# A change to a kernel

A Trainium2 kernel in Tile. Each change is traced through the code before it is run; then its result is given, and at the end why.

## The inputs

From the reference program:

~~~python
D_MODEL = 1024
BATCH = 1
SEQ = 256
DEPTH = 2
GRID_W = 64
CTX_LEN = 256
NORM_EPS = 1e-6
MLA_HEADS = 8
MLA_Q_RANK = 256
MLA_KV_RANK = 128
MLA_NOPE = 64
MLA_ROPE = 32
MLA_V = 64
MLA_WIDTH = MLA_HEADS * MLA_V
ROPE_BASE = 10000.0
Q_BLOCK = 128
POOL_WINDOWS = (2, 4, 8, 16)
POOL_WIDTH = 512
POOL_GROUP = POOL_WIDTH // len(POOL_WINDOWS)
GLA_HEADS = 4
GLA_DK = 64
GLA_DV = 128
GLA_KW = GLA_HEADS * GLA_DK
GLA_WIDTH = GLA_HEADS * GLA_DV
GLA_GATE_RANK = 16
GLA_TAU = 16.0
GLA_CHUNK = 64
N_BRANCH = 3
IN_NAMES = ('mla_q', 'mla_kv', 'mla_kr', 'mla_gate', 'pool_x', 'pool_gate',
            'gla_q', 'gla_k', 'gla_v', 'gla_af', 'gla_ab', 'gla_gate', 'merge')
IN_SIZES = (MLA_Q_RANK, MLA_KV_RANK, MLA_ROPE, MLA_WIDTH, POOL_WIDTH, POOL_WIDTH,
            GLA_KW, GLA_KW, GLA_WIDTH, GLA_GATE_RANK, GLA_GATE_RANK, GLA_WIDTH, N_BRANCH * D_MODEL)
D_IN = sum(IN_SIZES)
DEPTH_2 = 1
RWKV_WIDTH = D_MODEL // 2
RWKV_HEAD = 64
DECAY_RANK = 64
AAA_RANK = 64
def setup_inputs(seed=0):
    out = dict(first_inputs(seed))
    for name, value in second_inputs(seed + 1).items():
        if name != "x":
            out[name + "_2"] = value
    return out
def setup_inputs(seed=0):
    import zlib
    import numpy as np
    out = dict(_drawn_inputs(seed))
    spreads = {}
    factors = {'mla_q_norm': 8.0,
     'mla_kv_norm': 4.345,
     'gla_af_b': 3.654,
     'gla_ab_b': 3.695,
     'b_gate_2': 8.0,
     'rwkv_w2_2': 8.0,
     'rwkv_lnx_b_2': 4.798,
     's5_a_re_2': 200.0,
     's5_b_glu_2': 8.0,
     'ffn_conv_b_2': 3.582,
     's5_a_im_2': 36.768,
     's5_b_re_2': 50.632,
     's5_b_im_2': 51.384,
     's5_c_re_2': 50.936,
     's5_c_im_2': 50.888,
     's5_log_step_2': 39.232}
    for name, (base, spread) in spreads.items():
        noise = np.random.default_rng([zlib.crc32(name.encode()), seed]).standard_normal(out[name].shape)
        drawn = base * np.exp(spread * noise) if base else spread * noise
        out[name] = jnp.asarray(drawn.astype(out[name].dtype))
    for name, factor in factors.items():
        out[name] = (out[name] * factor).astype(out[name].dtype)
    return out
~~~

## The kernel

This version passes the check below. Parts that the changes do not touch are left out, as marked.

~~~python
from collections import deque
from contextlib import ExitStack
import numpy as np
import concourse.bass as bass
import concourse.tile as tile
from concourse import mybir
F32 = mybir.dt.float32
F32R = mybir.dt.float32r
I32 = mybir.dt.int32
U8 = mybir.dt.uint8
AF = mybir.ActivationFunctionType
ALU = mybir.AluOpType
AX = mybir.AxisListType.X
P = 128
# ... lines 15 to 99 left out
CH = 64
def _constants2():
# ... lines 102 to 105 left out
    tt = i % CH
    up = (tt[:, None] < t[None]).astype(np.float32)
# ... lines 108 to 139 left out
def host_unit(inp, key):
    kind = key[0]
    if kind == "mod":
        _, l, ch, half = key
        w = inp["mod_w"][l][half * 512:(half + 1) * 512, ch * 512:(ch + 1) * 512]
        return np.ascontiguousarray(w.reshape(4, P, 512).transpose(1, 0, 2)).reshape(P, UNIT)
    if kind == "win":
        _, l, a, b = key
        w = inp["w_in"][l]
        return _fill([_w_tile(_win_cols(w, *t), slice(None)) for t in (a, b) if t])
    if kind == "glav":
        _, l, half = key
# ... lines 152 to 163 left out
    if kind == "br":
        _, l, b, j = key
        w = inp[("w_branch_mla", "w_branch_pool", "w_branch_gla")[b]][l]
        return _fill([_w_tile(w, slice(P * i, P * (i + 1))) for i in range(j, j + 4)])
    if kind == "wo":
        _, l, j = key
# ... lines 170 to 215 left out
def block2_vectors(inp):
    g = lambda n: np.asarray(inp[n + "_2"])[0]
    v = Layout()
    for a, n in (("mpre", "norm_mix_pre"), ("mpost", "norm_mix_post"), ("fpre", "norm_ffn_pre"),
# ... lines 220 to 242 left out
class Col:
    def __init__(self, ap, slot, state):
        self.ap, self.slot, self.state = ap, slot, state
class Arena:
    def __init__(self, pool, n):
        self.pool, self.n = pool, n
        self.free = deque(range(n))
        self.slot, self.halves = {}, deque()
        self.low, self.count = n, 0
    def get(self, dt=F32):
        i = self.free.popleft()
        self.low = min(self.low, len(self.free))
        t = self.pool.tile([P, 512], dt, tag=f"s{i}", name=f"s{i}_{self.count}")
        self.count += 1
        self.slot[id(t)] = (i, t)
        return t
    def put(self, *ts):
        for t in ts:
            self.free.append(self.slot.pop(id(t))[0])
    def cols(self, n):
        if n == 512:
            t = self.get()
            return Col(t, t, None)
        if not self.halves:
            t = self.get()
            self.halves += [Col(t[:, 0:256], t, 0), Col(t[:, 256:512], t, 1)]
        return self.halves.popleft()
    def drop(self, *cs):
        for c in cs:
            if c.state is None:
                self.put(c.slot)
                continue
            mate = next((m for m in self.halves if m.slot is c.slot), None)
            if mate is not None:
                self.halves.remove(mate)
                self.put(c.slot)
            else:
                self.halves.append(c)
class B:
    def __init__(self, tc, ap, lay, ctx):
        self.tc, self.nc, self.ap, self.lay = tc, tc.nc, ap, lay
        self.order = []
        e = ctx.enter_context
        self.cp = e(tc.tile_pool(name="cp", bufs=1))
# ... lines 287 to 289 left out
        self.sm = e(tc.tile_pool(name="sm", bufs=4))
# ... lines 291 to 293 left out
        self.pmm = e(tc.tile_pool(name="pmm", bufs=4, space=bass.MemoryType.PSUM))
        self.pa = e(tc.tile_pool(name="pa", bufs=2, space=bass.MemoryType.PSUM))
        self.pb = e(tc.tile_pool(name="pb", bufs=2, space=bass.MemoryType.PSUM))
        self.S = Arena(e(tc.tile_pool(name="ar", bufs=1)), NSLOT)
        self.nlo, self.lo_every = 0, 4
# ... lines 299 to 303 left out
        self.vecs, self.mod = {}, {}
# ... lines 305 to 317 left out
    def _v(self, key, name, i):
        o, n = self.lay[key].at[name]
        t = self.vecs[key]
        return t[:, o:o + n] if i is None else t[:, o + i:o + i + 1]
    def unit(self, key):
        i = len(self.order)
        self.order.append(key)
        t = self.raw.tile([P, UNIT], F32, tag="raw", name=f"raw{i}")
        self.nc.sync.dma_start(t, self.ap["wts"][i])
        return t
    def unit_slots(self, key, n=4):
        i = len(self.order)
        self.order.append(key)
        ts = [self.S.get() for _ in range(n)]
# ... lines 332 to 342 stand in the diff
    def split_act(self, hi, lo, src):
        self.nc.scalar.copy(hi, src)
        self.nc.vector.tensor_sub(lo, src, hi)
    def mm3(self, ps, w, xs, cols, off=0, m=P, start=True, stop=True):
        hi, lo = w
        n, last = 0, 3 * len(xs) - 1
        for k, (xh, xl) in enumerate(xs):
            a, b = hi[:, off + k * m:off + (k + 1) * m], lo[:, off + k * m:off + (k + 1) * m]
            for u, v in ((a, xh), (a, xl), (b, xh)):
                self.nc.tensor.matmul(ps, u, v[:, cols], start=start and n == 0, stop=stop and n == last)
                n += 1
    def after(self, ts, value):
        c = self.sm.tile([P, 1], F32, tag="after", name="after")
        for i, t in enumerate(ts):
# ... lines 357 to 360 left out
    def token_sums(self, ps, c0, *accs, f=None):
        n = accs[0].shape[-1] // P
        f = self.ones[:, 0:1] if f is None else f
        for t in range(n):
            for i, a in enumerate(accs):
# ... lines 366 to 368 left out
    def bcast(self, r, n, pool):
        pb = pool.tile([P, 512], F32, tag="p", name="ps_rb")
        for i in range(n):
            self.nc.tensor.transpose(pb[:, i * P:(i + 1) * P], r[:, i:i + 1].broadcast_to((P, P)), self.ident)
        return pb
# ... lines 374 to 378 left out
        ps = pool.tile([P, 512], F32, tag="p", name="ps_ss")
        n = self.token_sums(ps, 0, acc)
        return self.bcast(self.rstd_cols(ps[:, :n], n, dim), n, pool)
    def rsqrt(self, m, n):
# ... lines 383 to 385 left out
        u = self.sm.tile([P, 16], F32, tag="u", name="u")[:, :n]
        nc.vector.tensor_scalar(r.bitcast(I32), m.bitcast(I32), -0.5, 1597463007.0, ALU.mult, ALU.add)
        nc.vector.tensor_mul(t, r, r)
        nc.vector.tensor_mul(t, t, m)
        nc.vector.scalar_tensor_tensor(r, t, -3.0, r, ALU.add, ALU.mult)
        nc.vector.tensor_mul(t, r, r)
# ... lines 392 to 398 stand in the diff
        n = ps.shape[-1]
        k = len(st["out"])
        if k == 0:
            st["acc"] = [S.cols(n) for _ in range(3 if nxt else 1)]
        terms = [S.cols(n) if k else a for a in st["acc"]]
        nc.scalar.activation(terms[0].ap, ps, AF.Square)
        o_ = S.cols(n)
        for i in range(n // 256):
            c = slice(256 * i, 256 * i + 256)
            if k == 7:
                nc.vector.tensor_scalar(o_.ap[:, c], ps[:, c], gain(k, i), None, ALU.mult)
            else:
                nc.scalar.mul(o_.ap[:, c], ps[:, c], gain(k, i))
        if nxt:
            for i in range(n // 256):
                c = slice(256 * i, 256 * i + 256)
                nc.vector.tensor_mul(terms[1].ap[:, c], o_.ap[:, c], xs[i][k])
            nc.scalar.activation(terms[2].ap, o_.ap, AF.Square)
        if k == 7:
            st["last"] = terms
        elif k:
            for e, a, t in zip((nc.vector, nc.gpsimd, nc.gpsimd), st["acc"], terms):
                e.tensor_add(a.ap, a.ap, t.ap)
            S.drop(*terms)
        st["out"].append(o_)
    def boundary(self, st, A, n, nxt=True):
        nc = self.nc
        sums = [(a.ap, t.ap) for a, t in zip(st["acc"], st["last"])]
        ps = self.pa.tile([P, 512], F32, tag="p", name="ps_ss")
        self.token_sums(ps, 0, *sums[0], f=self.c("mean"))
        m = self.sm.tile([P, 16], F32, tag="m", name="m")[:, :n]
        nc.vector.tensor_scalar(m, ps[:, :n], EPS, None, ALU.add)
        r = self.rsqrt(m, n)
        pr = self.bcast(r, n, self.pa)
        if not nxt:
            self.S.drop(*st["acc"], *st["last"])
            return pr, None, None
        ps = self.pb.tile([P, 512], F32, tag="p", name="ps_ss")
        self.token_sums(ps, 0, *sums[1], f=self.c("mean2"))
        self.token_sums(ps, n, *sums[2], f=self.c("mean"))
        self.S.drop(*st["acc"], *st["last"])
        t = self.sm.tile([P, 16], F32, tag="bt", name="bt")[:, :n]
        new = self.sm.tile([P, 16], F32, tag="bA", name="bA")[:, :n]
        nc.vector.tensor_mul(t, r, ps[:, n:2 * n])
        nc.vector.tensor_add(t, t, ps[:, :n])
        nc.vector.tensor_mul(t, t, r)
        nc.vector.tensor_add(new, A, t)
        pr2 = self.bcast(self.rsqrt(new, n), n, self.pb)
        return pr, pr2, new
def weave(chain, nc_, filler, nf):
    done = i = 0
    for _ in chain:
        i += 1
        while done * nc_ < i * nf and next(filler, 1) is None:
            done += 1
    for _ in filler:
        done += 1
    LOG.append(("weave", i, done))
def mix(a, c):
    for _ in a:
        next(c, None)
        yield
    for _ in c:
        yield
def mod_chunk(b, l, ch):
    nc = b.nc
    v = b.vec(f"l{l}")
    if l not in b.mod:
        b.mod[l] = [b.cp.tile([P, 8, 2], F32, name=f"{n}{l}") for n in ("shift", "G", "GP")]
    out = b.mod[l][ch // 2][:, 4 * (ch % 2):4 * (ch % 2) + 4]
    ps = b.pmm.tile([P, 512], F32, tag="p", name="pmod")
    for half in range(2):
        w = b.unit(("mod", l, ch, half))
# ... lines 472 to 475 left out
    nc.scalar.copy(t, ps)
    for q in range(4):
        nc.tensor.matmul(ps[:, 2 * q:2 * q + 2], t[:, q * P:(q + 1) * P], b.c("sel2"), start=True, stop=True)
    b.S.put(t)
    col = lambda n, o: v(n)[:, o:o + 4].unsqueeze(2).broadcast_to((P, 4, 2))
    nc.vector.tensor_tensor(out, ps[:, :8].rearrange("p (a c) -> p a c", c=2), col("modb", 4 * ch), ALU.add)
    if ch // 2 == 1:
        nc.vector.tensor_scalar(out, out, 1.0, None, ALU.add)
# ... lines 484 to 514 stand in the diff
    ALLC, XC = slice(0, 512), slice(256, 512)
    QC = ALLC if full else XC
    seqs = (0, 1) if full else (1,)
    q0 = 0 if full else 256
    NQ = 512 - q0
    v = b.vec(f"l{l}")
    if st is None:
        for ch in (0, 2):
            mod_chunk(b, l, ch)
        load_x(b, xs)
        ps = b.pa.tile([P, 512], F32, tag="p", name="ps_ss")
        for s_ in range(2):
            acc, t = S.cols(256), S.cols(256)
            for k in range(8):
                nc.scalar.activation((t if k else acc).ap, xs[s_][k], AF.Square)
                if k:
                    nc.vector.tensor_add(acc.ap, acc.ap, t.ap)
            b.token_sums(ps, 2 * s_, acc.ap, f=b.c("mean"))
            S.drop(acc, t)
        A = b.sm.tile([P, 16], F32, tag="bA", name="bA")[:, :4]
        nc.vector.tensor_scalar(A, ps[:, :4], EPS, None, ALU.add)
# ... lines 536 to 565 stand in the diff
        return ps
    def win_pair(a, c, cols_a, cols_c):
        u = b.unit(("win", l, a, c))
        for i, (tt, cols) in enumerate(((a, cols_a), (c, cols_c))):
            w = b.split(u[:, i * 1024:(i + 1) * 1024], 1024)
            yield column(w, f"z{l}_{tt[0]}{tt[1]}", cols)
    def win2(name, t, cols):
        return win_pair((name, t), (name, t + 1), cols, cols)
    misc = S.get()
    nc.scalar.copy(misc, pss[0])
    zkv, skv = S.get(), S.get()
    nc.scalar.activation(zkv, pss[1], AF.Identity, bias=b.c("zero"), scale=v("kvn", 0))
    nc.scalar.activation(skv, pss[1], AF.Square)
# ... lines 579 to 588 stand in the diff
        nc.scalar.activation(a[:, QC], ps[:, QC], AF.Identity, bias=b.c("zero"), scale=v("qn", i))
        nc.scalar.activation(s[:, QC], ps[:, QC], AF.Square)
        zq.append(a)
        sq.append(s)
    uq = b.unit_slots(("uq", l))
    ukv = b.unit_slots(("ukv", l))
    poolw = ukv[3]
    def mla_prep():
# ... lines 597 to 600 left out
        nc.vector.tensor_add(sq[0][:, QC], sq[0][:, QC], sq[1][:, QC])
        rq = b.rstd(sq[0][:, QC], 256, b.pb)
        qtab = S.get()
        nc.vector.tensor_mul(qtab[:, QC], b.c("rope")[:, QC], rq[:, :512 - q0])
# ... lines 605 to 608 left out
        ps = b.pa.tile([P, 512], F32, tag="p", name="pkr")
# ... lines 610 to 612 left out
        nc.scalar.copy(kr, ps)
        vt = []
        for t in range(4):
# ... lines 616 to 618 left out
            nc.scalar.copy(s, ps)
# ... lines 620 to 623 left out
    def head_scores(hd, qtab, kr):
        ps = b.pa.tile([P, 512], F32, tag="p", name="pq")
        for k in range(2):
            o = (hd % 2) * 256 + k * P
            nc.tensor.matmul(ps[:, QC], uq[hd // 2][:, o:o + P], zq[k][:, QC], start=k == 0, stop=k == 1)
        qh = S.get()
        nc.vector.tensor_mul(qh[:, QC], ps[:, QC], qtab[:, QC])
        ps = b.pa.tile([P, 512], F32, tag="p", name="pk")
# ... lines 632 to 640 left out
        pr = {}
        for sq_ in seqs:
            nk = 512 if sq_ else 256
            for qt in range(2):
# ... lines 645 to 650 left out
                p = S.cols(nk)
                nc.scalar.activation(p.ap, ps[:, :nk], AF.Exp, bias=mx[:, 0:1], scale=MLA_SCALE, accum_out=mx[:, 1:2])
                nc.vector.reciprocal(mx[:, 1:2], mx[:, 1:2])
                nc.vector.tensor_scalar(p.ap, p.ap, mx[:, 1:2], None, ALU.mult)
                pr[sq_, qt] = p
        S.put(qh, kh)
        return pr
    def head_values(hd, pr, vt, py):
        rows = slice(64 * (hd % 2), 64 * (hd % 2) + 64)
        for sq_ in seqs:
            nk = 512 if sq_ else 256
            for kp in range(nk // 256):
                ps = b.pa.tile([P, 512], F32, tag="p", name="ptr")
                for kk in range(2):
                    for qt in range(2):
                        o = (2 * kp + kk) * P
                        nc.tensor.transpose(ps[:, kk * 256 + qt * P:kk * 256 + (qt + 1) * P],
                                            pr[sq_, qt].ap[:, o:o + P], b.ident)
                pt = S.get()
                nc.scalar.copy(pt, ps)
# ... lines 671 to 675 left out
            S.drop(pr[sq_, 0], pr[sq_, 1])
    def silu2(ps):
        g = S.cols(NQ)
        nc.scalar.activation(g.ap, ps[:, QC], AF.Tanh, scale=0.5)
        nc.vector.scalar_tensor_tensor(g.ap, g.ap, 1.0, ps[:, QC], ALU.add, ALU.mult)
        return g
    def finish(y):
        hi, lo = S.get(F32R), S.get(F32R)
        b.split_act(hi[:, QC], lo[:, QC], y.ap)
        S.drop(y)
        return hi, lo
    ymla, mgate = [], []
    def mla_gates():
        for p2 in range(2):
            for ps in win2("mla_gate", 2 * p2, QC):
                mgate.append(silu2(ps))
                yield
    def mla_chain():
# ... lines 694 to 696 left out
        py = None
        def values(hd, pr):
            nonlocal py
            if hd % 2 == 0:
                py = b.pb.tile([P, 512], F32, tag="p", name="py")
            head_values(hd, pr, vt, py)
            if hd % 2:
                g = mgate[hd // 2]
                nc.vector.scalar_tensor_tensor(g.ap, py[:, QC], 0.5, g.ap, ALU.mult, ALU.mult)
                ymla.append(finish(g))
        for hd in range(8):
            pr = head_scores(hd, qtab, kr)
# ... lines 709 to 743 left out
        nc.vector.tensor_scalar(psh, v("ps"), 0.5, None, ALU.mult)
# ... lines 745 to 779 left out
    def gla_cols():
        for ps in win2("gla_q", 0, QC):
# ... lines 782 to 785 left out
        gv.extend(S.get() for _ in range(4))
        for half in range(2):
            u = b.unit(("glav", l, half))
            ws = [b.split(u[:, i * 1024:(i + 1) * 1024], 1024) for i in range(2)]
            for t in range(4):
# ... lines 791 to 799 left out
                nc.scalar.copy(gv[t][:, half * 256:half * 256 + 256], ps[:, :256])
                if t % 2:
                    yield
    def gla_decay():
# ... lines 804 to 815 left out
        for e in es:
            nc.scalar.activation(e, e, AF.Ln, bias=one)
        for e, a in zip(es, la):
# ... lines 819 to 821 left out
    def gla_head(hd):
        rows = slice(64 * (hd % 2), 64 * (hd % 2) + 64)
        qs, ks = q2[hd // 2], k2[hd // 2]
        U, Rr = la[hd], S.get()
        tot = b.sm.tile([P, 2], F32, tag="tot", name="tot")
        for s_ in range(2):
            c = slice(256 * s_, 256 * s_ + 256)
# ... lines 829 to 833 left out
        nc.scalar.copy(R3[:, :, 1:256], U3[:, :, 0:255])
        nc.vector.tensor_copy(U[64:128], Rr[64:128])
        yield
        bias = b.sm.tile([P, 2], F32, tag="bias", name="bias")
        nc.vector.tensor_mul(bias[:, 0:1], tot[:, 0:1], b.c("sgn")[:, 1:2])
        nc.vector.tensor_mul(bias[:, 1:2], tot[:, 1:2], b.c("sgn")[:, 3:4])
        ek = S.get()
        nc.scalar.activation(ek[:, 0:256], U[:, 0:256], AF.Exp, bias=bias[:, 0:1], scale=b.c("sgn")[:, 0:1])
        nc.scalar.activation(ek[:, 256:512], U[:, 256:512], AF.Exp, bias=bias[:, 1:2], scale=b.c("sgn")[:, 2:3])
        for d in range(2):
            o = slice(64 * d, 64 * d + 64)
            eng = nc.gpsimd if o == rows else nc.vector
            eng.tensor_mul(ek[o, 0:256], ek[o, 0:256], ks[rows, 0:256])
            eng.tensor_mul(ek[o, 256:512], ek[o, 256:512], qs[rows, 256:512])
        ps = b.pb.tile([P, 512], F32, tag="p", name="pst")
        for t in range(2):
            nc.tensor.transpose(ps[:, t * P:(t + 1) * P], ek[:, t * P:(t + 1) * P], b.ident)
        nc.scalar.copy(ek[:, 0:256], ps[:, 0:256])
        for t in range(2):
            nc.tensor.matmul(ps[:, 256:384], ek[:, t * P:(t + 1) * P], gv[t][:, hd * P:(hd + 1) * P],
                             start=t == 0, stop=t == 1)
        nc.scalar.copy(ek[:, 0:P], ps[:, 256:384])
        yield
        A, Ao = S.get(), S.get()
        pd = b.pb.tile([P, 512], F32, tag="p", name="pd")
        tiles = [t for t in range(4) if t // 2 in seqs]
        lo = tiles[0] * P
# ... lines 861 to 863 left out
        nc.scalar.mul(A[:, lo:], pd[:, lo:], 2.0)
# ... lines 865 to 867 left out
        for lv in range(8):
# ... lines 869 to 877 left out
            Z, K_ = b.zb[b.nz % 3], b.kz[b.nz % 3]
# ... lines 879 to 886 left out
            ps = b.pb.tile([P, 512], F32, tag="p", name="plv")
# ... lines 888 to 891 left out
            if lv < 7:
                mk = b.mask[:, lv * P:(lv + 1) * P].unsqueeze(1).broadcast_to((P, n // P, P))
                nc.vector.copy_predicated(A[:, lo:].rearrange("p (t i) -> p t i", i=P), mk,
                                          ps[:, lo:].rearrange("p (t i) -> p t i", i=P))
            else:
                nc.scalar.copy(Ao[:, lo:], ps[:, lo:])
            yield
        po = b.pb.tile([P, 512], F32, tag="p", name="po")
        for t in tiles:
            c = slice(t * P, (t + 1) * P)
            hv = slice(hd * P, (hd + 1) * P)
            nc.tensor.matmul(po[:, c], gv[t][:, hv], A[:, c], start=True, stop=False)
            nc.tensor.matmul(po[:, c], gv[t ^ 1][:, hv], Ao[:, c], start=False, stop=t < 2)
            if t >= 2:
                nc.tensor.matmul(po[:, c], ek[:, 0:P], ek[:, c], start=False, stop=True)
        S.put(A, Ao, U, Rr, ek)
        o_, s_ = S.cols(NQ), S.cols(NQ)
        nc.scalar.activation(s_.ap, po[:, QC], AF.Square)
        nc.scalar.mul(o_.ap, po[:, QC], v("gn", 0))
        r_ = b.rstd(s_.ap, P, b.pb)
        nc.vector.tensor_mul(o_.ap, o_.ap, r_[:, :NQ])
        S.drop(s_)
        yield
        return o_
# ... lines 916 to 927 stand in the diff
                o_ = outs[2 * p2 + i]
                nc.vector.scalar_tensor_tensor(g.ap, o_.ap, 0.5, g.ap, ALU.mult, ALU.mult)
                S.drop(o_)
                ygla.append(g)
    def cat(*gens):
        for g in gens:
# ... lines 934 to 941 left out
    if full:
        masks()
    def mods():
        for ll, ch in [(l, 4), (l, 5)] + [(1, ch) for ch in (0, 2, 1, 3) if full]:
            mod_chunk(b, ll, ch)
            yield
    weave(mla_chain(), 20, cat(mla_gates(), mods(), gla_cols()), 16 if full else 12)
    weave(gla_chain(), 48, cat(merge(0, ymla), pooling(), merge(1, ypool)), 24)
    if full:
        b.lo_every = 1 << 30
        weave(s5_prepare(b), 19, merge(2, ygla), 8)
        b.lo_every = 4
    else:
        for _ in merge(2, ygla):
            pass
    for t in h:
        S.put(*t)
    merged = []
    for j in range(8):
        hi, lo = S.get(F32R), S.get(F32R)
        nc.scalar.mul(hi[:, QC], mg[j].ap, 0.5)
        nc.vector.scalar_tensor_tensor(lo[:, QC], mg[j].ap, 0.5, hi[:, QC], ALU.mult, ALU.subtract)
# ... lines 964 to 982 stand in the diff
        xs[s_] = []
        for k2 in range(4):
            t = b.slot[s_][k2]
            b.nc.sync.dma_start(t, b.ap["xc"][s_, k2])
            xs[s_] += [t[:, 0:256], t[:, 256:512]]
def first_block(b):
    nc = b.nc
    th = b.S.get()
    tv = th[:, :256].rearrange("p (k c) -> p k c", c=32)
    nc.sync.dma_start(b.sc, b.ap["cc"])
    nc.scalar.activation(tv, b.sc, AF.Tanh, scale=0.5)
# ... lines 994 to 1009 stand in the diff
    nc = b.nc
    t = lambda nm: b.sm.tile([P, 16], F32, tag=nm, name=nm)[:, :n]
    k, r, p, x0 = t("ex_k"), t("ex_r"), t("ex_p"), t("ex_x")
    ki = b.sm.tile([P, 16], I32, tag="ex_i", name="ex_i")[:, :n]
    nc.vector.tensor_scalar(x0, x, -87.0, 88.0, ALU.max, ALU.min)
    nc.vector.tensor_scalar(k, x0, 1.4426950408889634, MAGIC, ALU.mult, ALU.add)
# ... lines 1016 to 1027 left out
def s5_prepare(b):
    v = b.vec("b2")
    nc, S = b.nc, b.S
# ... lines 1031 to 1062 left out
    for t in (sn, cs):
        nc.scalar.activation(t, t, AF.Sin, bias=zero, scale=6.283184)
# ... lines 1065 to 1085 left out
    tt = [S.get() for _ in range(2)]
# ... lines 1087 to 1091 left out
    nc.vector.tensor_tensor(w3(tt[0]), w3(cci), kib, ALU.mult)
    nc.vector.tensor_sub(cre, cre, tt[0])
    nc.vector.tensor_tensor(w3(cimn), w3(ccr), kib, ALU.mult)
    nc.vector.tensor_tensor(w3(tt[1]), w3(cci), krb, ALU.mult)
    nc.vector.tensor_add(cimn, cimn, tt[1])
    nc.vector.tensor_scalar(cimn, cimn, -1.0, None, ALU.mult)
    cren = tt[0]
    nc.vector.tensor_scalar(cren, cre, -1.0, None, ALU.mult)
    S.put(tt[1], ccr, cci)
    b.s5 = {"rho": rho, "w": [], "tab": []}
    for i, t in enumerate((cre, cren, cimn)):
# ... lines 1103 to 1108 left out
    ring = [(S.get(), S.get()) for _ in range(2)]
# ... lines 1110 to 1127 left out
def second_block(b, xs, st, A):
    nc = b.nc
    X = xs[1]
    C = slice(0, 256)
    S = b.S
    v = b.vec("b2")
    def pairs(h):
        return [(a, c) for a, c, _ in h]
    def halves():
        r_ = S.get(F32R)
        return r_[:, 0:256], r_[:, 256:512], r_
    def column(w, name):
        ps = b.pmm.tile([P, 512], F32, tag="p", name=name)
        b.mm3(ps[:, C], w, hp, C)
        return ps
    def win(*ts):
        u = b.unit(("win2", *ts))
# ... lines 1145 to 1168 stand in the diff
    def c2(name, i=0, n=None):
        o, w = lay.at[name]
        n = w if n is None else n
        o += i
        s_ = o // 512
        assert (o + n - 1) // 512 == s_, name
        return cslots[s_][:, o - s_ * 512:o - s_ * 512 + n]
# ... lines 1176 to 1180 left out
    for o_, n in ((hw0, "w0"), (ha0, "a0"), (ka2, "ka"), (hbg, "bg"), (hbglu, "bglu")):
        nc.vector.tensor_scalar(o_, v(n), 0.5, None, ALU.mult)
    nc.vector.tensor_scalar(oka, v("ka"), -0.5, 1.0, ALU.mult, ALU.add)
    def shifted(i, ps):
        t = S.cols(256)
# ... lines 1186 to 1189 left out
    def s5_chain():
        sbr, sbi = b.unit_slots(("s5b",), 2)
        s5w = [S.get() for _ in range(3)]
        for i, t in enumerate(s5w):
# ... lines 1194 to 1196 left out
        for i in range(16):
            tab = S.get()
            nc.sync.dma_start(tab, b.s5["tab"][i])
            if i % 4 == 0:
                py = b.pmm.tile([P, 512], F32, tag="p", name="py5")
            rows = slice(32 * (i % 4), 32 * (i % 4) + 32)
            bc = slice((i // 4) * P, (i // 4 + 1) * P)
            ps = b.pmm.tile([P, 512], F32, tag="p", name="bu")
# ... lines 1205 to 1221 left out
            for n, (w_, x_) in enumerate(((cre, t1[:, 0:256]), (cren, t1[:, 256:512]), (cimn, t2[:, 0:256]),
# ... lines 1223 to 1238 left out
        for q in range(4):
            w = b.split(wg[:, q * 512:(q + 1) * 512], 512)
            ps = b.pmm.tile([P, 512], F32, tag="p", name="glu")
            b.mm3(ps[:, C], w, pairs(ysp), C)
            th = S.cols(256)
            nc.scalar.activation(th.ap, ps[:, C], AF.Tanh, bias=hbglu[:, q:q + 1], scale=0.5)
# ... lines 1245 to 1249 left out
            S.drop(th)
            o5.append((hi, lo, r_))
        S.drop(*us)
        S.put(*[t[2] for t in ysp])
    p = {t: shifted(t, ps) for t, ps in zip(order[:3], pss)}
    p[order[3]] = shifted(order[3], column(b.split(rest, 1024), "y"))
    for i in range(4, 14, 2):
        for t, ps in zip(order[i:i + 2], win(*order[i:i + 2])):
            p[t] = shifted(t, ps)
    us = []
    def s5_cols():
        for i in range(0, 4, 2):
            for ps in win(14 + i, 15 + i):
                t = S.cols(256)
                nc.scalar.copy(t.ap, ps[:, C])
# ... lines 1265 to 1267 left out
    def rwkv_chain():
# ... lines 1269 to 1275 left out
        for q in range(4):
            kk_, sq = S.cols(256), S.cols(256)
# ... lines 1278 to 1282 left out
            S.drop(sq)
# ... lines 1284 to 1347 left out
        for nm, src in (("b", BT), ("k", KT), ("v", VT)):
# ... lines 1349 to 1357 left out
        G = {}
# ... lines 1359 to 1418 left out
        for Lm, _, X_ in Ys:
# ... lines 1420 to 1437 left out
        for c in range(4):
# ... lines 1439 to 1465 left out
            for hd in range(8):
# ... lines 1467 to 1470 left out
                nc.tensor.matmul(pyo[rows, qc], U[rr, hc], G[hd][rr, g0:g0 + CH], start=False, stop=True)
            yc = lambda q: ys[q].ap[:, t0:t0 + CH]
            for q in range(4):
                nc.scalar.copy(yc(q), pyo[:, q * 64:q * 64 + 64])
# ... lines 1475 to 1491 left out
        S.put(M, *W, *Ys, *[G[i] for i in range(8)], *AR, *tok.values())
        nk = b.pa.tile([P, 512], F32, tag="p", name="nk2")
        for q in range(4):
            ps = b.pb.tile([P, 512], F32, tag="p", name="pmean")
            nc.tensor.matmul(ps[:, C], c2("bmean"), ys[q].ap, start=True, stop=True)
            nc.vector.tensor_sub(ys[q].ap, ys[q].ap, ps[:, C])
            sq = S.cols(256)
# ... lines 1499 to 1502 left out
            S.drop(sq)
# ... lines 1504 to 1508 left out
        for q in range(4):
            hb = head_bcast(rnk, q)
            pg = b.pb.tile([P, 512], F32, tag="p", name="pg")
# ... lines 1512 to 1518 left out
            S.drop(ys[q], bonus[q])
# ... lines 1520 to 1522 left out
        S.drop(p[12], p[13])
# ... lines 1524 to 1526 left out
    def merge_gates(br):
        for j in range(0, 8, 2):
            for i, ps in enumerate(win(18 + 8 * br + j, 19 + 8 * br + j)):
                k = 8 * br + j + i
                th = S.cols(256)
                nc.scalar.activation(th.ap, ps[:, C], AF.Tanh, bias=hbg[:, k:k + 1], scale=0.5)
                gates.append(th)
                yield
    def merge(br, y):
        g = None if gates else merge_gates(br)
        for j in range(0, 8, 2):
            if j % 4 == 0:
                bu = b.unit(("br2", br, j))
            for i in range(2):
                if g:
                    next(g)
                jj = j + i
                th = gates.pop(0)
                w = b.split(bu[:, (jj % 4) * 512:(jj % 4 + 1) * 512], 512)
                pb_ = b.pmm.tile([P, 512], F32, tag="p", name="pbr")
                b.mm3(pb_[:, C], w, pairs(y), C)
                nc.vector.scalar_tensor_tensor(th.ap, th.ap, 1.0, pb_[:, C], ALU.add, ALU.mult)
                if mg[jj] is None:
                    mg[jj] = th
                else:
                    nc.vector.tensor_add(mg[jj].ap, mg[jj].ap, th.ap)
                    S.drop(th)
# ... lines 1554 to 1558 left out
    def merge1():
        held = gates[:]
        del gates[:]
        yield from merge(1, o5)
        gates.extend(held)
    def spread():
        g = merge_gates(0)
        for i, _ in enumerate(s5_chain()):
            if i % 2:
                next(g, None)
            yield
    weave(rwkv_chain(), 38, cat(s5_cols, spread, merge1), 29)
    for _ in merge(0, yr):
        pass
    S.put(*[t[2] for t in h])
    merged = []
    for j in range(8):
        r_ = S.get(F32R)
        hi, lo = r_[:, 0:256], r_[:, 256:512]
        nc.scalar.mul(hi, mg[j].ap, 0.5)
        nc.vector.scalar_tensor_tensor(lo, mg[j].ap, 0.5, hi, ALU.mult, ALU.subtract)
        merged.append((hi, lo, r_))
        S.drop(mg[j])
    st = {"out": []}
    for j in range(0, 8, 2):
        u = b.unit(("wo2", j))
        for i in range(2):
            w = b.split(u[:, i * 1024:(i + 1) * 1024], 1024)
            ps = b.pmm.tile([P, 512], F32, tag="p", name="pwo2")
# ... lines 1588 to 1594 stand in the diff
    for j in range(nf):
        zs = []
        if j > 1:
            u = b.unit(("up", j))
        for i in range(2):
            if j < 2 and 2 * j + i < 3:
                ps = pss[2 * j + i]
            else:
                ps = column(b.split(rest if j == 1 else u[:, i * 1024:(i + 1) * 1024], 1024), "pup")
            col = j + i * nf
            z = S.cols(256)
            nc.scalar.activation(z.ap, ps[:, C], AF.Identity, bias=v("cb", col), scale=v("cw", 2 * 2 * nf + col))
# ... lines 1607 to 1612 left out
        hi, lo = r_[:, 0:256], r_[:, 256:512]
        b.split_act(hi, lo, zs[0].ap)
        S.drop(*zs)
        f.append((hi, lo, r_))
    S.put(*[t[2] for t in h])
    st = {"out": []}
    n = 0
    ps = None
    for un in range(11):
        u = b.unit(("down", un))
        for i in range(2):
            hi, lo = b.split(u[:, i * 1024:(i + 1) * 1024], 1024)
            for k8 in range(8):
                k = n % nf
                if k == 0:
                    ps = b.pmm.tile([P, 512], F32, tag="p", name="pdn")
                b.mm3(ps[:, C], (hi, lo), pairs(f[k:k + 1]), C, off=k8 * P, start=k == 0, stop=k == nf - 1)
                if k == nf - 1:
                    b.collect(st, ps[:, C], lambda k, i: v("fpost", k), [X], nxt=False)
                n += 1
    S.put(*[t[2] for t in f])
    pr, _, _ = b.boundary(st, A, 2, nxt=False)
    rs = S.cols(256)
    nc.scalar.copy(rs.ap, pr[:, C])
    for k in range(8):
        o_ = st["out"][k]
        if k % 3 == 2:
            nc.gpsimd.tensor_mul(o_.ap, o_.ap, rs.ap)
            nc.gpsimd.tensor_add(o_.ap, o_.ap, X[k])
        else:
            nc.vector.tensor_mul(o_.ap, o_.ap, pr[:, C])
            nc.vector.tensor_add(o_.ap, o_.ap, X[k])
        nc.sync.dma_start(b.ap["out"][k], o_.ap)
    S.drop(*st["out"], rs)
def build(tc, ap, lay):
    with ExitStack() as ctx:
# ... lines 1649 to 1655 stand in the diff
NU = {"first": 2 * (12 + 24 + 2 + 2 + 6 + 4), "second": 4 + 7 + 2 + 8 + 1 + 4 + 4 + 22 + 11}
def host_inputs(inp):
    inp = {k: np.asarray(a) for k, a in inp.items()}
    xc = np.stack([inp["ctx"][0].T, inp["x"][0].T]).reshape(2, 4, 2, P, L)
    arrays = {"xc": np.ascontiguousarray(xc.transpose(0, 1, 3, 2, 4)).reshape(2, 4, P, 2 * L)}
    cc = np.zeros((P, 8, 32), np.float32)
    cc[:, :, 0] = inp["c_ctx"].reshape(8, P).T
# ... lines 1663 to 1674 left out
def make(inp, n_units):
# ... lines 1676 to 1681 left out
    with tile.TileContext(nc) as tc:
        b = build(tc, ap, lay)
        assert len(b.order) == n_units, len(b.order)
    arrays["wts"] = np.stack([host_unit(inp, k) for k in b.order])
# ... lines 1686 to 1691 left out
~~~

## The check

Each version is built for the chip and then run in the instruction-level simulator with its race detector on. The run must end, and the outputs must be finite and agree with the reference within bounds. A version can fail by a data race, a semaphore race, a deadlock, NaN or inf, wrong values, a read of memory that it has not written, or a refusal by the build. The simulator fills memory that was never written with NaN and refuses most reads of bytes that still belong to an earlier tile. Tile gives a tile its slot at its first write; tiles of one tag take their slots in the order in which the code first writes them, while other ready work may be reordered; a deadlock over slots is found when the kernel is built.

## Change 1, to the kernel above

~~~diff
--- before.py
+++ after.py
@@ -332,11 +332,11 @@
         for j, t in enumerate(ts):
             self.nc.sync.dma_start(t, self.ap["wts"][i, :, j * 512:(j + 1) * 512])
         return ts
-    def split(self, src, n):
+    def split(self, src, n, pool=False):
         hi = self.whp.tile([P, 1024], F32R, tag="wh", name=f"wh{self.nlo}")
         lo = self.wlp.tile([P, 1024], F32R, tag="wl", name=f"wl{self.nlo}")
         self.nc.scalar.copy(hi[:, :n], src)
-        eng = self.nc.gpsimd if self.nlo % self.lo_every == self.lo_every - 1 else self.nc.vector
+        eng = self.nc.gpsimd if pool or self.nlo % self.lo_every == self.lo_every - 1 else self.nc.vector
         eng.tensor_sub(lo[:, :n], src, hi[:, :n])
         self.nlo += 1
         return hi, lo
@@ -392,7 +392,7 @@
         nc.vector.tensor_mul(t, t, m)
         nc.vector.tensor_scalar(u, t, -0.375 / 32, 1.25 / 8, ALU.mult, ALU.add)
         nc.vector.tensor_mul(u, u, t)
-        nc.vector.scalar_tensor_tensor(r, u, -0.9375, r, ALU.add, ALU.mult)
+        self.chain_end = nc.vector.scalar_tensor_tensor(r, u, -0.9375, r, ALU.add, ALU.mult)
         return r
     def collect(self, st, ps, gain, xs, nxt=True):
         nc, S = self.nc, self.S
@@ -484,31 +484,41 @@
         nc.vector.tensor_tensor(out, out, col("pre", 4 * (ch - 2)), ALU.mult)
     elif ch // 2 == 2:
         nc.vector.tensor_tensor(out, out, col("post", 4 * (ch - 4)), ALU.mult)
-def build_h(b, k, xs, seqs, gain, shift, pr2, hi, lo):
+def build_h(b, k, xs, seqs, gain, shift, pr2, hi_, lo_):
     nc = b.nc
     for i, s_ in enumerate(seqs):
         c = slice(256 * i, 256 * i + 256)
+        hi, lo = (hi_[:, c], lo_[:, c])
         u = b.S.cols(256)
         nc.vector.scalar_tensor_tensor(u.ap, xs[s_][k], gain(k, s_), pr2[:, c], ALU.mult, ALU.mult)
         if shift is None:
-            nc.scalar.copy(hi[:, c], u.ap)
-            nc.vector.tensor_sub(lo[:, c], u.ap, hi[:, c])
+            nc.scalar.copy(hi, u.ap)
+            nc.vector.tensor_sub(lo, u.ap, hi)
         else:
-            nc.scalar.activation(hi[:, c], u.ap, AF.Identity, bias=shift(k, s_))
-            nc.vector.scalar_tensor_tensor(lo[:, c], u.ap, shift(k, s_), hi[:, c], ALU.add, ALU.subtract)
+            nc.scalar.activation(hi, u.ap, AF.Identity, bias=shift(k, s_))
+            nc.vector.scalar_tensor_tensor(lo, u.ap, shift(k, s_), hi, ALU.add, ALU.subtract)
         b.S.drop(u)
-def update_x(b, k, st, xs, seqs, pr, rs):
+def update_x(b, k, st, xs, s_, pr, rs):
     nc = b.nc
     o_ = st["out"][k]
-    for i, s_ in enumerate(seqs):
-        c = slice(256 * i, 256 * i + 256)
-        if rs is not None and i == 0:
-            nc.gpsimd.tensor_mul(o_.ap[:, c], o_.ap[:, c], rs.ap)
-            nc.gpsimd.tensor_add(xs[s_][k], xs[s_][k], o_.ap[:, c])
-        else:
-            nc.vector.tensor_mul(o_.ap[:, c], o_.ap[:, c], pr[:, c])
-            nc.vector.tensor_add(xs[s_][k], xs[s_][k], o_.ap[:, c])
+    if rs is not None and (k < 2 or k % 2):
+        nc.gpsimd.tensor_mul(o_.ap, o_.ap, rs.ap)
+        nc.gpsimd.tensor_add(xs[s_][k], xs[s_][k], o_.ap)
+    else:
+        with b.tc.issue_after(b.chain_end.ins):
+            nc.vector.tensor_mul(o_.ap, o_.ap, pr[:, 0:256])
+            nc.vector.tensor_add(xs[s_][k], xs[s_][k], o_.ap)
     b.S.drop(o_)
+def enter(b, st, xs, s_, A, h, gain, shift):
+    pr, pr2, new = b.boundary(st, A, 2)
+    rs = b.S.cols(256)
+    b.nc.scalar.copy(rs.ap, pr[:, 0:256])
+    for k in range(8):
+        update_x(b, k, st, xs, s_, pr, rs)
+        build_h(b, k, xs, (s_,), gain, shift, pr2, *h(k))
+        if k == 7:
+            b.S.drop(rs)
+        yield new
 def trunk(b, l, xs, st, A):
     nc, S = b.nc, b.S
     full = l == 0
@@ -536,30 +546,35 @@
         pr2 = b.bcast(b.rsqrt(A, 4), 4, b.pb)
         for ch in (1, 3):
             mod_chunk(b, l, ch)
-    else:
-        pr, pr2, A = b.boundary(st, A, 4)
-        rs = S.cols(256)
-        nc.scalar.copy(rs.ap, pr[:, 0:256])
     shift, G = b.mod[l][0], b.mod[l][1]
-    h = []
+    gain_, shift_ = (lambda k, s_: G[:, k, s_:s_ + 1]), (lambda k, s_: shift[:, k, s_:s_ + 1])
     ws, pss = [], []
     for a, c in ((("misc", 0), ("kv", 0)), (("gla_k", 0), ("gla_k", 1))):
         u = b.unit(("win", l, a, c))
         for i, tt in enumerate((a, c)):
-            if len(ws) < 3:
-                ws.append(b.split(u[:, i * 1024:(i + 1) * 1024], 1024))
-                pss.append(b.pmm.tile([P, 512], F32, tag="p", name=f"z{l}_{tt[0]}{tt[1]}"))
-    for k in range(8):
-        if st is not None:
-            update_x(b, k, st, xs, (0, 1), pr, rs)
-        hi, lo = S.get(F32R), S.get(F32R)
-        build_h(b, k, xs, (0, 1), lambda k, s_: G[:, k, s_:s_ + 1], lambda k, s_: shift[:, k, s_:s_ + 1], pr2, hi, lo)
-        h.append((hi, lo))
+            ws.append(b.split(u[:, i * 1024:(i + 1) * 1024], 1024, pool=st is not None))
+            pss.append((b.pb if tt[1] else b.pmm).tile([P, 512], F32, tag="p", name=f"z{l}_{tt[0]}{tt[1]}"))
+    if st is None:
+        h = []
+        for k in range(8):
+            h.append((S.get(F32R), S.get(F32R)))
+            build_h(b, k, xs, (0, 1), gain_, shift_, pr2, *h[k])
+            for w, ps in zip(ws, pss):
+                b.mm3(ps, w, h[k:], ALLC, off=k * P, start=k == 0, stop=k == 7)
+        S.put(*b.slot[0])
+    else:
+        h, st = st
+        xpart = enter(b, st, xs, 1, A[:, 2:4], lambda k: [t[:, XC] for t in h[k]], gain_, shift_)
+        A = next(xpart)
         for w, ps in zip(ws, pss):
-            b.mm3(ps, w, h[k:], ALLC, off=k * P, start=k == 0, stop=k == 7)
-    if st is not None:
-        S.drop(rs)
-    S.put(*b.slot[0])
+            b.mm3(ps[:, 0:256], w, h, slice(0, 256))
+        for k in range(8):
+            if k:
+                next(xpart)
+            for w, ps in zip(ws, pss):
+                b.mm3(ps[:, XC], w, h[k:], XC, off=k * P, start=k == 0, stop=k == 7)
+        for _ in xpart:
+            pass
     def column(w, name, cols):
         ps = b.pmm.tile([P, 512], F32, tag="p", name=name)
         b.mm3(ps[:, cols], w, h, cols)
@@ -579,10 +594,8 @@
     q2, k2, gv, la = [], [], [], []
     k2.append(S.get())
     nc.scalar.copy(k2[0], pss[2])
-    w = b.split(u[:, 1024:2048], 1024)
-    ps = column(w, f"z{l}_gla_k1", ALLC)
     k2.append(S.get())
-    nc.scalar.copy(k2[1], ps)
+    nc.scalar.copy(k2[1], pss[3])
     zq, sq = [], []
     for i, ps in enumerate(win2("q", 0, QC)):
         a, s = S.get(), S.get()
@@ -916,12 +929,15 @@
     ygla = []
     def gla_chain():
         gla_decay()
+        b.kz, b.zb = [S.get() for _ in range(3)], [S.get() for _ in range(3)]
+        for t in (*b.kz, *b.zb):
+            nc.gpsimd.memset(t, 0.0)
         yield
         outs = []
         for p2 in range(2):
             for i in range(2):
                 outs.append((yield from gla_head(2 * p2 + i)))
-        S.put(*q2, *k2, *gv)
+        S.put(*q2, *k2, *gv, *b.kz, *b.zb)
         for p2 in range(2):
             for i, ps in enumerate(win2("gla_gate", 2 * p2, QC)):
                 g = silu2(ps)
@@ -964,19 +980,45 @@
         merged.append((hi, lo))
         S.drop(mg[j])
     GP = b.mod[l][2]
-    st = {"out": []}
+    outs = [{"out": []} for _ in seqs]
+    def take(i, ps):
+        b.collect(outs[i], ps, lambda k, _: GP[:, k, seqs[i]:seqs[i] + 1], [xs[seqs[i]]])
+    held = []
     for j in range(0, 8, 2):
         u = b.unit(("wo", l, j))
         for i in range(2):
             w = b.split(u[:, i * 1024:(i + 1) * 1024], 1024)
             ps = b.pmm.tile([P, 512], F32, tag="p", name="pwo")
-            b.mm3(ps[:, QC], w, merged, QC)
             if full and j + i == 0:
                 load_x(b, xs)
-            b.collect(st, ps[:, QC], lambda k, i: GP[:, k, seqs[i]:seqs[i] + 1], [xs[s_] for s_ in seqs])
+            if full and j > 2:
+                b.mm3(ps[:, 0:256], w, merged, slice(0, 256))
+                take(0, ps[:, 0:256])
+                held.append(w)
+                continue
+            b.mm3(ps[:, QC], w, merged, QC)
+            for n, s_ in enumerate(seqs):
+                take(n, ps[:, 256 * s_:256 * s_ + 256])
+    if not full:
+        for t in merged:
+            S.put(*t)
+        return outs[0], A
+    nG, nsh = b.mod[1][1], b.mod[1][0]
+    nh = [(S.get(F32R), S.get(F32R)) for _ in range(8)]
+    ctx = enter(b, outs[0], xs, 0, A[:, 0:2], lambda k: [t[:, 0:256] for t in nh[k]],
+                lambda k, s_: nG[:, k, s_:s_ + 1], lambda k, s_: nsh[:, k, s_:s_ + 1])
+    for w in held:
+        next(ctx)
+        ps = b.pmm.tile([P, 512], F32, tag="p", name="pwo")
+        b.mm3(ps[:, XC], w, merged, XC)
+        take(1, ps[:, XC])
+        next(ctx)
+    for _ in ctx:
+        pass
+    S.put(*b.slot[0])
     for t in merged:
         S.put(*t)
-    return st, A
+    return (nh, outs[1]), A
 def load_x(b, xs):
     b.slot = [[b.S.get() for _ in range(4)], b.xt]
     for s_ in range(2):
@@ -994,16 +1036,11 @@
     nc.vector.scalar_tensor_tensor(tv, tv, 1.0, b.sc, ALU.add, ALU.mult)
     nc.vector.tensor_scalar(b.sc, tv, 0.5, None, ALU.mult)
     b.S.put(th)
-    b.kz = [b.S.get() for _ in range(3)]
     b.nz = 0
-    b.zb = [b.S.get() for _ in range(3)]
-    for t in (*b.kz, *b.zb):
-        nc.gpsimd.memset(t, 0.0)
     xs = [None, None]
     st = A = None
     for l in range(2):
         st, A = trunk(b, l, xs, st, A)
-    b.S.put(*b.kz, *b.zb)
     return xs, st, A
 MAGIC = 12582912.0
 def exp_exact(b, x, n):
@@ -1145,24 +1182,23 @@
         for i, t in enumerate(ts):
             w = b.split(u[:, i * 1024:(i + 1) * 1024], 1024)
             yield column(w, f"y{t}")
-    def enter(st, g, keys):
+    def enter2(st, g, keys):
         h, ws, pss = [], [], []
-        pr, pr2, new = b.boundary(st, A, 2)
         for key in keys:
             u = b.unit(key)
             for i in range(2):
                 if len(ws) < 3:
-                    ws.append(b.split(u[:, i * 1024:(i + 1) * 1024], 1024))
+                    ws.append(b.split(u[:, i * 1024:(i + 1) * 1024], 1024, pool=True))
                     pss.append(b.pmm.tile([P, 512], F32, tag="p", name="pen"))
-        for k in range(8):
-            update_x(b, k, st, xs, (1,), pr, None)
+        def tile_(k):
             h.append(halves())
-            build_h(b, k, xs, (1,), lambda k, s_: v(g, k), None, pr2, h[k][0], h[k][1])
+            return h[k][0:2]
+        for k, new in enumerate(enter(b, st, xs, 1, A, tile_, lambda k, s_: v(g, k), None)):
             for w, ps in zip(ws, pss):
                 b.mm3(ps[:, C], w, pairs(h[k:]), C, off=k * P, start=k == 0, stop=k == 7)
         return h, new, pss, u[:, 1024:2048]
     order = [12, 13, 4, 5, 6, 7, 0, 1, 2, 3, 8, 9, 10, 11]
-    h, A, pss, rest = enter(st, "mpre", [("win2", *order[0:2]), ("win2", *order[2:4])])
+    h, A, pss, rest = enter2(st, "mpre", [("win2", *order[0:2]), ("win2", *order[2:4])])
     hp = pairs(h)
     cslots = b.unit_slots(("c2",), 3)
     lay = b.lay["const2"]
@@ -1588,7 +1624,7 @@
             b.mm3(ps[:, C], w, pairs(merged), C)
             b.collect(st, ps[:, C], lambda k, i: v("mpost", k), [X])
     S.put(*[t[2] for t in merged])
-    h, A, pss, rest = enter(st, "fpre", [("up", 0), ("up", 1)])
+    h, A, pss, rest = enter2(st, "fpre", [("up", 0), ("up", 1)])
     hp = pairs(h)
     f = []
     nf = FF // P
@@ -1649,7 +1685,7 @@
         b = B(tc, ap, lay, ctx)
         assert ONLY is None
         xs, st, A = first_block(b)
-        second_block(b, xs, st, A[:, 2:4])
+        second_block(b, xs, st, A)
         LOG.append((b.S.low, len(b.S.free)))
         return b
 ONLY = None
~~~

### Trace

**Step 1. The hunks, in order.**
- `split` gains `pool`, which puts the `tensor_sub` into `lo` (tag `wl`) on GpSimd.
- `rsqrt` stores its last VectorE instruction as `chain_end`.
- `build_h` slices `hi_`/`lo_` per sequence. `update_x` handles one sequence with 256 columns. `enter` is a new generator: boundary, `rs`, then eight trips.
- `trunk` head: four weights, with the fourth PSUM tile from `pb`; at l=1, `h` comes in from the previous layer.
- `gla_k1` now comes from `pss[3]`.
- `kz`/`zb` are allocated and zeroed in `gla_chain`, and freed there.
- `trunk` tail: `outs` per sequence, `held` weights, `nh` of 8 pairs, a context `enter`, and a tuple return.
- `first_block`: `kz`/`zb` removed.
- `second_block`: `enter2` around `enter`, and `A` passed whole.

**Step 2. `split` with `pool`.** The operands are `src`, a slice of the raw SBUF tile `u`, and `hi`/`lo` in SBUF. GpSimd cannot reach PSUM, and none of the three is there. This closes on `u = b.unit(...)`.

**Step 3. `update_x` and `chain_end`.** Can the edge form a cycle? `enter` calls `boundary`, which with `nxt=True` runs `rsqrt` twice, so `chain_end` is the second one. Each later `tensor_mul` in `update_x` is traced after it, and `chain_end` reads nothing that `update_x` writes. The GpSimd branch (k = 0, 1, 3, 5, 7) reads `rs.ap` in SBUF; VectorE reads `pr` in PSUM for k = 2, 4, 6. The operands are legal and no cycle appears.

**Step 4. PSUM in the `trunk` head.** At l=0, `pmm` holds misc, kv and gla_k0 (3 of 4). `pb` holds `pr2` and gla_k1 (2 of 2). At l=1 `pb` is first written by `ps_ss`, then `pr2`, then gla_k1, which takes the slot of `ps_ss` once the sums have been read. `pa` holds `ps_ss` and `pr`. No wait on a slot closes on itself. The buffer counts of `whp` and `wlp` are in left-out lines, so whether four live weights fit cannot be read here; the same goes for `NSLOT`.

**Step 5. l=0 accumulation.** On trip k, `h.append((S.get(F32R), S.get(F32R)))` makes `len(h) == k + 1`, so `h[k:]` has one element. `mm3` computes `last = 2` and issues 3 matmuls at `off=k*P`. At k=0 `start` is true, and at k=7 `stop` is true. `build_h` for `h[k]` comes just before. This is right because the list grows.

**Step 6. Tail at l=0.** j=0 and 2 process both sequences: each of `outs[0]`, `outs[1]` reaches 4 entries. j=4 and 6 give `outs[0]` 4 more (8 in all, with `last` set at k=7) and put 4 weights in `held`. The `held` loop then takes `outs[1]` through k=4..7, and two `next(ctx)` per trip make 8 context trips. `take` evaluates its lambda inside `collect`, with its own parameter `i`, so GP is indexed by the right sequence. `A[:, 0:2]` holds the context sums, since the l=0 sums were placed at `2 * s_`.

**Step 7. What `nh` contains on return.** `nh = [(S.get(F32R), S.get(F32R)) for _ in range(8)]` makes 8 pairs of 512 columns. The context `enter` receives `[t[:, 0:256] for t in nh[k]]`, so only columns 0 to 255 of each tile are written. Columns 256 to 511 of all 16 tiles are unwritten when `trunk` returns `(nh, outs[1])`.

**Step 8. Entry at l=1.** `h, st = st` binds `h` to the complete list, length 8. `A = next(xpart)` runs the boundary with `A[:, 2:4]` and trip 0, which writes `h[0][0][:, XC]` and `h[0][1][:, XC]` only. The context products `b.mm3(ps[:, 0:256], w, h, slice(0, 256))` read written columns: 24 matmuls each, complete groups. The later start in columns XC clears bits of the bank but leaves finished data, as the Trainium skill's PSUM page states.

**Step 9. First x trip, k=0.** The line is `b.mm3(ps[:, XC], w, h[k:], XC, off=k * P, start=k == 0, stop=k == 7)`. Does `h[k:]` still mean one element? It does not: `h` has 8 entries, so `h[0:]` has 8 and `last = 23`. Inside `mm3`, element 0 reads `h[0]` columns 256:512, which are written. Element 1 reads `v[:, cols]` with `v = h[1][0]`, `cols = slice(256, 512)`. The writer of those bytes is `build_h` for k=1, reached only by `next(xpart)` on the next trip, later in the program. Dependency tracking turns that later write into one that waits for the read; it cannot put it before. Thus the fourth matmul for the first weight reads bytes not written under this tile, on every schedule. If the slot's bytes were held by an earlier tile, the read is refused; if never written, they hold the NaN fill. Either way it is a read of unwritten memory.

**Step 10. Middle and last trips.** At k=3, `h[3:]` has 5 entries, with offsets 384 to 1023; entries 4..7 are still unwritten. At k=7 one entry is read correctly. No slice leaves the weight tile. Even with finite bytes, `h[7]` would be added eight times, so values would be wrong as well, but that comes after the illegal read.

**Step 11. `enter2`.** `tile_` appends one `halves()` per trip before `build_h`, so `pairs(h[k:])` has one element. `h[k][0:2]` gives hi and lo. This form keeps the growing list and closes.

**Step 12. `kz`, `zb` and the x slots.** Each layer zeroes all six tiles before `gla_head` selects `b.zb[b.nz % 3]`, and frees them after the last head. `S.put(*b.slot[0])` follows the initial build at l=0, and again after `load_x` has taken a fresh set and the context trips are done: one put per get. Nothing is left over.

**Step 13. Weighing.** The certain fault is at l=1, trip k=0: `h[k:]` over a full list reads the x halves of `h[1]` to `h[7]` before `build_h` writes them. The hidden pool sizes could only bring an earlier build refusal, for which no printed line speaks. The forecast is that the run stops on a read of memory that this tile has not written.

Verdict before the run: it reads memory that it has not written, or goes out of bounds (chance of passing: 3 in 100).

### Result

The version read memory that it had not written, or went out of bounds.

~~~text
RuntimeError: Attempt to read data for sbuf tensor s46_328_4988 (id: 671) accessed memory that's potentially conflicting with
  - s46_270_3992 (line 255, 
~~~

## Trying a fix

Step 9 found it. The refused tile s46_328_4988 (id 671) is likely one of the `nh` tiles of step 7; slot 46's earlier tile s46_270_3992 (line 255, where the message is cut) still owns bytes there. Each trip needs only its own `h[k]`.

~~~diff
--- before.py
+++ after.py
@@ -573,5 +573,5 @@
                 next(xpart)
             for w, ps in zip(ws, pss):
-                b.mm3(ps[:, XC], w, h[k:], XC, off=k * P, start=k == 0, stop=k == 7)
+                b.mm3(ps[:, XC], w, h[k:k + 1], XC, off=k * P, start=k == 0, stop=k == 7)
         for _ in xpart:
             pass
~~~

Each trip now issues three matmuls per weight on the pair that `build_h` has just written, so every offset is multiplied once and the group closes at k=7. The growing lists at l=0 and in `enter2` are already right. No tile or slot is added, and the build had reached the run. What remains is a later fault hidden by this one, perhaps in the moved `kz` and `zb` or the edges behind `chain_end`; a pass is likely. Chance of passing: 88 in 100.

The patched version passed the check.

The passing run confirms that the one-entry slice ends the refusal and that values agree with the reference; the patched version was not run on a chip. The patch cures the fault without added order and gives up no part of the change. That the refused tile is one of the `nh` tiles stays a likelihood. No run tested the other hunks alone.

## Why change 1 failed

By the stated check, most reads of bytes that still belong to an earlier tile are refused, and tracking cannot move a write ahead of a read that stands earlier in the code. Before the change, `h` grew by one entry per trip, so `h[k:]` held only the pair just built. A chip would be harmed too (not run): by the code's arithmetic, stale and repeated products would be summed into the projections.

The trace in hindsight. The cause was right. Step 9 decided it, resting on step 7. The repeated addition of step 10 is real in the failing version: per weight, 36 pair terms stand in place of 8, and 28 of them come before their write. The patched version removes it with the same slice. Step 4 left the `whp`/`wlp` counts and `NSLOT` open, as those lines are left out; the pass of the patched version settles them for the build and simulator only, and likewise the `chain_end` ordering of step 3 and the slots of step 12.

To carry over. When a list that used to grow by one entry per trip is instead allocated whole beforehand, recount every open slice such as `h[k:]`, and check that each entry it takes has been written in the columns read by that trip.
